# A change to a kernel

A Trainium2 kernel in Tile. Each change is traced through the code before it is run; then its result is given, and at the end why.

## The inputs

From the reference program:

~~~python
D_MODEL = 1024
BATCH = 1
SEQ = 1024
DEPTH = 2
DEC_BATCH = 1
DEC_SEQ = 1024
PAST_LEN = 128
N_EVEN = (DEPTH + 1) // 2
N_ODD = DEPTH // 2
EPS = 1e-5
D_SSD = D_MODEL
SSD_HEAD_DIM = 64
SSD_HEADS = D_SSD // SSD_HEAD_DIM
SSD_GROUPS = 2
SSD_STATE = 64
SSD_CHUNK = 128
D_CONV = 5
CONV_CH = D_SSD + 2 * SSD_GROUPS * SSD_STATE
D_ATT = D_MODEL
DA_HEAD_DIM = 64
DA_HEADS = D_ATT // (2 * DA_HEAD_DIM)
Q_BLOCK = 128
N_BUCKETS = 32
MAX_DISTANCE = 128
IN_AB = D_SSD + CONV_CH + 2 * SSD_HEADS + 4 * D_ATT
D_AB = D_SSD + D_ATT
D_S5 = D_MODEL
S5_GROUP = 16
S5_GROUPS = D_S5 // S5_GROUP
S5_STATE = 64
IN_C = 2 * D_S5
kernel_name = 'hybrid_ssd_diffattn_s5_encoder'
_first_inputs = setup_inputs
_narrow_inputs = setup_inputs
~~~

The reference program's inputs, by name, type and shape:

~~~text
x_prompt: float32 [1, 1024, 1024]
x_sample: float32 [1, 1024, 1024]
norm_w: float32 [2, 1024]
final_norm_w: float32 [1024]
rel_bias: float32 [32, 8]
w_in_ab: float32 [1, 1024, 6432]
conv_w: float32 [1, 5, 1280]
conv_b: float32 [1, 1280]
ssd_dt_bias: float32 [1, 2, 16]
ssd_A_log: float32 [1, 2, 16]
ssd_D: float32 [1, 16]
ssd_norm_w: float32 [1, 1024]
diff_lambda: float32 [1, 4, 64]
diff_subln_w: float32 [1, 128]
w_out_ab: float32 [1, 2048, 1024]
w_in_c: float32 [1, 1024, 2048]
s5_lambda_re: float32 [1, 2, 64, 64]
s5_lambda_im: float32 [1, 2, 64, 64]
s5_log_dt: float32 [1, 2, 64]
s5_B_re: float32 [1, 64, 64, 16]
s5_B_im: float32 [1, 64, 64, 16]
s5_C_re: float32 [1, 2, 64, 16, 64]
s5_C_im: float32 [1, 2, 64, 16, 64]
s5_D: float32 [1, 1024]
w_glu: float32 [1, 1024, 1024]
b_glu: float32 [1, 1024]
w_out_c: float32 [1, 1024, 1024]
~~~

## The kernel

This version passes the check below. Parts that the changes do not touch are left out, as marked.

~~~python
import math
from contextlib import ExitStack, contextmanager
import numpy as np
import concourse.bass as bass
import concourse.bacc as bacc
import concourse.tile as tile
from concourse import mybir
from concourse.bass_utils import run_bass_kernel_spmd
from concourse.masks import make_identity
F32 = mybir.dt.float32
F32R = mybir.dt.float32r
BF16 = mybir.dt.bfloat16
I32 = mybir.dt.int32
AF = mybir.ActivationFunctionType
AL = mybir.AluOpType
AX = mybir.AxisListType
PSUM = bass.MemoryType.PSUM
DRAM = bass.MemoryType.DRAM
S = 1024
D = 1024
NT = 8
H_SSD = 16
H_ATT = 8
EPS = 1e-5
VPRIO = 1000000
EVD, EVS, EVG = 5, 6, 8
SLATE = 400
EB, ACOMB = 4, 2
HFAST = True
WB, WR, AR = 18, 3, 2
ALOD = (1, 3)
TOPL = 2048
LOD = ()
LOD = ()
GACT = 8
TENG = (0, 0)
MENG = (0, 1)
SENG = (0, 0, 0, 1, 0, 0)
MB, TB, BB, HB, XB, INK = 2, 3, 3, 3, 3, 1
Z0, X0, DT0, Q0, K0, V0, G0 = 0, 1024, 2304, 2336, 3360, 4384, 5408
BUCKET_EDGES = (8, 12, 16, 23, 32, 46, 64, 91)
def bucket_onehot():
    rel = np.arange(-1023, 1024)
    n = np.abs(rel)
    b = np.where(n < 8, n, 7 + sum((n >= e).astype(np.int64) for e in BUCKET_EDGES))
    b = b + np.where(rel > 0, 16, 0)
    oh = np.zeros((32, TOPL), np.float32)
    oh[b, np.arange(2047)] = 1.0
    return oh
class Kern:
    def __init__(self, ctx, tc, ins, outs):
        self.ctx, self.tc, self.nc = ctx, tc, tc.nc
        self.i = ins
        self.outs = outs
        self.n = 0
        self.queue = []
        self.dram = ctx.enter_context(tc.tile_pool(name="dram", bufs=1, space=DRAM))
        self.const = ctx.enter_context(tc.tile_pool(name="const", bufs=1))
        self.wp = ctx.enter_context(tc.tile_pool(name="wp", bufs=1))
        self.ap_ = ctx.enter_context(tc.tile_pool(name="actp", bufs=1))
        self.io = ctx.enter_context(tc.tile_pool(name="io", bufs=1))
        self.ps = ctx.enter_context(tc.tile_pool(name="ps", bufs=1, space=PSUM))
    def nm(self, p):
        self.n += 1
        return f"{p}_{self.n}"
    def dt_(self, shape, name, dt=F32):
        return self.dram.tile(shape, dt, tag=name, name=name)
    def ct(self, shape, name, dt=F32):
        return self.const.tile(shape, dt, tag=name, name=name)
    def psq(self):
        return self.ps.tile([128, 512], F32, tag="q", name=self.nm("q"), bufs=3)
    def psv(self):
        return self.ps.tile([128, 512], F32, tag="pv", name=self.nm("pv"), bufs=1)
    def pst(self):
        return self.ps.tile([128, 512], F32, tag="tr", name=self.nm("tr"), bufs=2)
    def psd(self):
        t = self.cur["ps"]
        return self.ps.tile([128, 512], F32, tag=t, name=self.nm(t), bufs=2)
    def hot(self):
        return self.tc.high_priority(offset=0)
    @contextmanager
    def stream(self, vec, pool=None, bufs=0):
        old = getattr(self, "cur", None)
        self.cur = dict(ps="tr" if vec else "dn", px="v" if vec else "p", ev=(pool, bufs))
        if vec:
            with self.tc.high_priority(offset=VPRIO):
                yield
        else:
            yield
        self.cur = old
    def dma(self, out, in_):
        self.nc.sync.dma_start(out=out, in_=in_)
    def mm(self, out, l, r, start, stop):
        self.nc.tensor.matmul(out, lhsT=l, rhs=r, start=start, stop=stop)
    def tt(self, out, a, b, op, eng=None):
        (eng or self.nc.vector).tensor_tensor(out=out, in0=a, in1=b, op=op)
    def stt(self, out, a, sc, b, op0, op1):
        self.nc.vector.scalar_tensor_tensor(out=out, in0=a, scalar=sc, in1=b, op0=op0, op1=op1)
    def ts(self, out, a, s1, op0, s2=None, op1=None):
        if op1 is None:
            self.nc.vector.tensor_scalar(out=out, in0=a, scalar1=s1, scalar2=None, op0=op0)
        else:
            self.nc.vector.tensor_scalar(out=out, in0=a, scalar1=s1, scalar2=s2, op0=op0, op1=op1)
    def act(self, out, in_, func=AF.Copy, **kw):
        self.nc.scalar.activation(out=out, in_=in_, func=func, **kw)
    def tp(self, out, in_, n=128):
        self.nc.tensor.transpose(out, in_, self.ident[:n, :n])
    C4 = dict(ab=2, E=3, G=2, x=2, y=4)
    def c4(self, sp, tag, shape=(128, 1024)):
        n = int(np.prod(shape[1:]))
        t = sp.tile([128, 1028 if tag == "ab" else 1024], F32, tag=tag, name=self.nm(tag), bufs=self.C4[tag])
        t = t[:shape[0], :n]
        if len(shape) == 3:
            t = t.rearrange("p (a b) -> p a b", b=shape[2])
        return t
    def rsqrt(self, pool, src, n, mul, add, extra=None, tag="rs", fast=False):
        nc = self.nc
        tag = self.cur["px"] + tag
        x = pool.tile([128, n], F32, tag=tag + "x", name=self.nm("rsx"), bufs=2)
        i_ = pool.tile([128, n], I32, tag=tag + "i", name=self.nm("rsi"), bufs=2)
        y = pool.tile([128, n], F32, tag=tag + "y", name=self.nm("rsy"), bufs=2)
        u = pool.tile([128, n], F32, tag=tag + "u", name=self.nm("rsu"), bufs=2)
        if extra is None:
            self.ts(x, src, mul, AL.mult, add, AL.add)
        else:
            self.stt(x, src, mul, extra, AL.mult, AL.add)
        self.ts(i_, x.bitcast(I32), 1, AL.logical_shift_right)
        self.ts(y.bitcast(I32), i_, -1, AL.mult, 0x5F3759DF, AL.add)
        if not fast:
            g = nc.gpsimd
            for _ in range(3):
                self.tt(u, y, y, AL.mult, g)
                self.tt(u, u, x, AL.mult, g)
                g.tensor_scalar(out=u, in0=u, scalar1=-0.5, scalar2=1.5, op0=AL.mult, op1=AL.add)
                self.tt(y, y, u, AL.mult, g)
            return y
        self.ts(x, x, -0.5, AL.mult)
        for _ in range(3):
            if n == 1:
                self.stt(u, y, x, y, AL.mult, AL.mult)
            else:
                self.tt(u, y, y, AL.mult)
                self.tt(u, u, x, AL.mult)
            self.stt(y, u, 1.5, y, AL.add, AL.mult)
        return y
    def setup(self):
# ... lines 147 to 149 left out
        def mask(name, cm, pat, base):
            t = self.ct([128, 128], name)
            nc.gpsimd.affine_select(out=t, in_=self.ones, pattern=[[pat, 128]], channel_multiplier=cm,
                                    base=base, compare_op=AL.is_ge, fill=0.0)
            return t
# ... lines 155 to 159 left out
        with nc.allow_non_contiguous_dma(reason="small"):
# ... lines 161 to 166 left out
            self.dma(self.snw, i["ssd_norm_w"][0].rearrange("(b p) -> p b", p=128))
            self.cb = self.ct([128, 10], "cb")
            self.dma(self.cb, i["conv_b"][0].rearrange("(b p) -> p b", p=128))
            self.gb = self.ct([128, 8], "gb")
            self.dma(self.gb, i["b_glu"][0].rearrange("(b p) -> p b", p=128))
        self.ts(self.cw, self.cw, 0.5, AL.mult)
        self.ts(self.cb, self.cb, 0.5, AL.mult)
        self.ts(self.gb, self.gb, 0.5, AL.mult)
        self.subw = self.ct([128, 1], "subw")
        with nc.allow_non_contiguous_dma(reason="small"):
# ... lines 177 to 186 left out
        with self.tc.tile_pool(name="lam", bufs=1) as p:
            lq = p.tile([128, 4, 64], F32, tag="lq", name="lq")
            self.dma(lq, i["diff_lambda"].rearrange("o a b -> o (a b)").to_broadcast([128, 256]))
            pr = p.tile([128, 2, 64], F32, tag="pr", name="lpr")
            self.tt(pr, lq[:, 0::2, :], lq[:, 1::2, :], AL.mult)
            sm = p.tile([128, 2], F32, tag="sm", name="lsm")
# ... lines 193 to 197 left out
    def setup_bias(self, pool):
        nc = self.nc
        oh = pool.tile([32, TOPL], F32, tag="oh", name="oh")
        self.dma(oh, self.i["onehot"])
        rb = pool.tile([32, 8], F32, tag="rb", name="rb")
        self.dma(rb, self.i["rel_bias"])
        bh = pool.tile([8, TOPL], F32, tag="bh", name="bh")
# ... lines 205 to 215 left out
    def tick(self):
        if self.queue:
            self.queue.pop(0)()
    def load_w(self, w, c0, k0=0):
        hi, lo = [], []
        for k in range(8):
            raw = self.wp.tile([128, 512], F32, tag="raw", name=self.nm("raw"), bufs=WR)
            self.dma(raw, w[k0 + k * 128:k0 + k * 128 + 128, c0:c0 + 512])
            h = self.wp.tile([128, 512], F32R, tag="whl", name=self.nm("wh"), bufs=WB)
            l = self.wp.tile([128, 512], F32R, tag="whl", name=self.nm("wl"), bufs=WB)
            self.act(h, raw)
            self.tt(l, raw, h.bitcast(F32), AL.subtract, None if k in LOD else self.nc.gpsimd)
            hi.append(h)
            lo.append(l)
        return hi, lo
    def slots(self):
        return [[None, None], [None, None]]
    def slot(self):
        return tuple(self.ap_.tile([128, 4, 512], F32R, tag="act", name=self.nm("ac"), bufs=8)
                     for _ in range(2))
    def load_half(self, sl, th, hf):
        for kq in range(2):
            a = sl[kq][hf] = self.slot()
            for k in range(4):
                raw = self.wp.tile([128, 512], F32, tag="ar", name=self.nm("ar"), bufs=AR)
                self.dma(raw, th[hf][4 * kq + k])
                self.act(a[0][:, k, :], raw)
                self.tt(a[1][:, k, :], raw, a[0][:, k, :].bitcast(F32), AL.subtract,
                        None if k in ALOD else self.nc.gpsimd)
    def load_slots(self, th):
        sl = self.slots()
        for hf in range(2):
            self.load_half(sl, th, hf)
        return sl
    def store_T(self, th, t, kq, f):
        c = slice((t % 4) * 128, (t % 4) * 128 + 128)
        self.dma(th[t // 4][4 * kq:4 * kq + 4, :, c].rearrange("k p t -> p k t"), f)
    def mm_fm(self, out, sl, w, cb, hf):
        hi, lo = w
        c = slice(cb * 128, cb * 128 + 128)
        for k in range(8):
            ah, al = sl[k // 4][hf]
            wh, wl = hi[k][:, c], lo[k][:, c]
            self.mm(out, wh, ah[:, k % 4, :], k == 0, False)
            self.mm(out, wh, al[:, k % 4, :], False, False)
            self.mm(out, wl, ah[:, k % 4, :], False, k == 7)
    def mm_tm(self, out, sl, w, t):
        hi, lo = w
        c = slice((t % 4) * 128, (t % 4) * 128 + 128)
        for k in range(8):
            ah, al = sl[k // 4][t // 4]
            wh, wl = hi[k], lo[k]
            self.mm(out, ah[:, k % 4, c], wh, k == 0, False)
            self.mm(out, ah[:, k % 4, c], wl, False, False)
            self.mm(out, al[:, k % 4, c], wh, False, k == 7)
    def tr_split(self, src, kq, hi, lo, cols):
        p = self.pst().rearrange("p (k t) -> p k t", t=128)
        for k in range(4):
            self.tp(p[:, k, :], src[:, (kq * 4 + k) * 128:(kq * 4 + k) * 128 + 128])
        self.split(p, hi[:, :, cols], lo[:, :, cols])
    def split(self, p, hi, lo, scale=1.0):
        self.act(hi, p, AF.Copy, scale=scale)
        if isinstance(scale, float) and scale == 1.0:
            self.tt(lo, p, hi.bitcast(F32), AL.subtract)
        else:
            self.stt(lo, p, scale, hi.bitcast(F32), AL.mult, AL.subtract)
    def sumsq(self, x, acc, j=None):
        if j is None:
            j = self.io.tile([128, x.free_size()], BF16, tag=self.cur["px"] + "junk", name=self.nm("junk"), bufs=1)
        self.act(j, x, AF.Square, accum_out=acc)
    def small(self, n, tag="sm"):
        return self.io.tile([128, n], F32, tag=self.cur["px"] + tag, name=self.nm(tag), bufs=4)
    def tr_split2(self, src, hi, lo, cols, scale=1.0, wcol=None, ps=None):
        p = (ps or self.psd)().rearrange("p (k t) -> p k t", t=128)
        for k in range(4):
            self.tp(p[:, k, :], src[:, k * 128:k * 128 + 128])
        if wcol is None:
            self.split(p, hi[:, :, cols], lo[:, :, cols], scale)
        else:
            q = src.rearrange("p (k t) -> p k t", t=128)
            self.tt(q, p, wcol.unsqueeze(2).to_broadcast([128, 4, 128]), AL.mult)
            self.act(hi[:, :, cols], q)
            self.tt(lo[:, :, cols], q, hi[:, :, cols].bitcast(F32), AL.subtract, self.nc.gpsimd)
    def norm_first(self, sl, x, nw, p):
        wb = p.tile([128, 1024], F32, tag="wb", name="wb", bufs=1)
        self.dma(wb, nw.unsqueeze(0).to_broadcast([128, 1024]))
        jk = p.tile([128, 1024], BF16, tag="jk", name="jk", bufs=1)
        for hf in range(2):
            a = [self.slot(), self.slot()]
            sl[0][hf], sl[1][hf] = a
            xt = p.tile([128, 4, 1024], F32, tag="xt", name=self.nm("xt"), bufs=2)
            ss = p.tile([128, 4], F32, tag="ss", name=self.nm("ss"), bufs=2)
# ... lines 308 to 312 left out
            for t in range(4):
                for kq in range(2):
# ... lines 315 to 320 left out
                    self.split(q, a[kq][0][:, :, o], a[kq][1][:, :, o])
    def norm_rows(self, sl, rows, nw, r, ps=None):
        x = {}
        def load(t):
            x[t] = [self.ev(), self.ev()]
            for kq in range(2):
                self.dma(x[t][kq], rows(t)[:, kq * 512:kq * 512 + 512])
        def scale(t):
            for kq in range(2):
                self.ts(x[t][kq], x[t][kq], r(t), AL.mult)
        def one(t):
            hf, c = t // 4, slice((t % 4) * 128, (t % 4) * 128 + 128)
            if t % 4 == 0:
                sl[0][hf], sl[1][hf] = self.slot(), self.slot()
            for kq in range(2):
                self.tr_split2(x[t][kq], sl[kq][hf][0], sl[kq][hf][1], c, wcol=nw[:, 4 * kq:4 * kq + 4], ps=ps)
        def first(t):
            with self.tc.high_priority(offset=VPRIO):
                if t == 0:
                    load(t)
                    scale(t)
                if t < 7:
                    load(t + 1)
                one(t)
                if t < 7:
                    scale(t + 1)
        return [lambda t=t: first(t) for t in range(8)]
    def ev(self, dt=F32):
        pool, bufs = self.cur["ev"]
        return pool.tile([128, 512], dt, tag="ev", name=self.nm("ev"), bufs=bufs)
    def silu2(self, p, out):
        th = self.ev()
        self.act(th, p, AF.Tanh, scale=0.5)
        self.stt(out, th, 1.0, p, AL.add, AL.mult)
    def scratch(self, s):
# ... lines 356 to 359 left out
        for nb in range(2):
            for n in ("v", "g", "z"):
                d[n, nb] = self.dt_([8, 128, 512], f"{n}{s}_{nb}")
        for b in range(11):
            d["xr", b] = self.dt_([128, 1024], f"xr{s}_{b}")
        for a in range(2):
            d["u", a] = self.dt_([1024, 512], f"u{s}_{a}")
        for nb in range(2):
            d["x2", nb] = self.dt_([8, 128, 512], f"x2{s}_{nb}")
        d["xs"] = self.dt_([8, 128, 8, 128], f"xs{s}")
        for n in ("ys", "ya", "hg", "yc"):
            d[n] = [self.dt_([8, 128, 512], f"{n}{s}_{hf}") for hf in range(2)]
        d["acs"] = self.dt_([2, 8, 16, 128], f"acs{s}")
        for c in range(7):
            d["hb", c] = self.dt_([128, 512], f"hb{s}_{c}")
# ... lines 375 to 385 left out
        for blk in (2, 0, 1):
# ... lines 387 to 400 left out
    def conv(self, s, d, sp, x):
        dtT = x["dtT"] = self.c4(sp, "y", (32, 1024))
        self.dma(dtT, d["xr", 10][0:32])
        for b in (8, 9, 0, 1, 2, 3, 4, 5, 6, 7):
# ... lines 405 to 416 left out
            else:
                n = "BT" if b == 8 else "CT"
                o = x[n] = sp.tile([128, 1024], F32, tag=n, name=self.nm(n), bufs=1)
                oT = x["B"] = sp.tile([128, 8, 128], F32, tag="Bt", name=self.nm("Bt"), bufs=1) if b == 8 else x["B"]
# ... lines 421 to 431 left out
    def proj_qk(self, s, sl, d):
        w = self.i["w_in_ab"][0]
        for which, c0 in (("q", Q0), ("k", K0)):
            for blk in range(2):
                ww = self.load_w(w, c0 + blk * 512)
                for cb in range(4):
                    h = blk * 4 + cb
                    for hf in range(2):
# ... lines 440 to 447 left out
                        yield 5.2
    def proj_tm(self, s, sl, d, which, c0, nxt=None):
        w = self.i["w_in_ab"][0]
        for nb in range(2):
# ... lines 452 to 466 left out
    def ssd_dt(self, x, d, sp):
        nc = self.nc
        SH = (128, 2, 8, 16)
        def t(n, shape=SH):
            return sp.tile(list(shape), F32, tag="dt_" + n, name=self.nm(n), bufs=1)
# ... lines 472 to 485 left out
        self.act(ef, ef, AF.Exp, scale=-1.0)
# ... lines 487 to 501 left out
        def sums(lf, lb):
            p = self.pst()
            for dr, l in ((0, lf), (1, lb)):
                self.mm(p[:, dr * 128:dr * 128 + 128], l, a[:, dr].rearrange("p c h -> p (c h)"), True, True)
            return p[:, 0:256]
# ... lines 507 to 526 left out
    def load_x(self, d, c, sp):
        xc = self.c4(sp, "x", (128, 16, 64))
        self.dma(xc.rearrange("p h e -> p (h e)"), d["xs"][c].rearrange("p b e -> p (b e)"))
        return xc
    def ssd_state(self, x, xc, c, dr, sp):
        xw = self.c4(sp, "y", (128, 16, 64))
        self.tt(xw, xc, x["w"][:, dr, c].unsqueeze(2).to_broadcast([128, 16, 64]), AL.mult)
        p = self.pst()
        for g in range(2):
            self.mm(p[64 * g:64 * g + 64, :], x["B"][:, c, 64 * g:64 * g + 64],
                    xw[:, 8 * g:8 * g + 8, :], True, True)
        return p
    def ssd(self, s, x, d, sp):
# ... lines 540 to 542 left out
        for c in range(7, 0, -1):
# ... lines 544 to 546 left out
            Hn = sp.tile([128, 8, 64], F32, tag="Hf", name=self.nm("Hb"), bufs=2)
# ... lines 548 to 557 left out
        for c in range(8):
            xc = self.load_x(d, c, sp)
            ct = slice(c * 128, c * 128 + 128)
            M = []
            for g in range(2):
                hs = slice(8 * g, 8 * g + 8)
                gr = slice(64 * g, 64 * g + 64)
                AB = []
# ... lines 566 to 570 left out
                E = AB[1]
# ... lines 572 to 578 left out
                P = sp.tile([128, 2, 128], F32, tag="P", name=self.nm("P"), bufs=1)
                self.tt(P[:, 0, :], cb[:, 0:128], self.UI, AL.mult)
                self.tt(P[:, 1, :], cb[:, 0:128], self.LI, AL.mult)
                G = []
# ... lines 583 to 599 left out
            if c < 7:
                Hbc = sp.tile([128, 8, 64], F32, tag="Hbl", name=self.nm("Hbl"), bufs=1)
# ... lines 602 to 624 left out
            if c < 7:
                p = self.ssd_state(x, xc, c, 0, sp)
                pv = p.rearrange("p (h e) -> p h e", e=64)
                Hn = sp.tile([128, 8, 64], F32, tag="Hf", name=self.nm("Hf"), bufs=2)
# ... lines 629 to 642 left out
    def ssd_out(self, ys, c, yf, zt, sp):
# ... lines 644 to 647 left out
        for kq in range(2):
            f = sp.tile([128, 4, 128], F32, tag="yf", name=self.nm("yf"), bufs=2)
# ... lines 650 to 657 left out
    def head(self, s, h, d, hp):
        nc = self.nc
        nb, hc = h // 4, slice((h % 4) * 128, (h % 4) * 128 + 128)
        Kt = {}
        for m in (1, 0):
            Kt[m] = hp.tile([128, 1024], F32R, tag="K", name=self.nm("K"), bufs=3)
# ... lines 664 to 671 left out
        V = {}
        for q in range(2):
            vr = hp.tile([128, 4, 128], F32, tag="Vr", name=self.nm("Vr"), bufs=1)
            self.dma(vr, d["v", nb][q * 4:q * 4 + 4, :, hc].rearrange("k p e -> p k e"))
            for n in ("vh", "vl"):
                V[n, q] = hp.tile([128, 4, 128], F32R, tag="V", name=self.nm("V"), bufs=4)
            VENG = nc.gpsimd
            VENG.tensor_copy(out=V["vh", q], in_=vr)
            self.tt(V["vl", q], vr, V["vh", q].bitcast(F32), AL.subtract, VENG)
        s0 = hp.tile([128, 8], F32, tag="s0", name=self.nm("s0"), bufs=2)
        for half in range(2):
            oall = hp.tile([128, 4, 128], F32, tag="oall", name=self.nm("oall"), bufs=2)
            ssq = hp.tile([128, 4], F32, tag="ssq", name=self.nm("ssq"), bufs=2)
            gt = hp.tile([128, 4, 128], F32, tag="gt", name=self.nm("gt"), bufs=2)
            w0 = 512 if half == 0 else 0
            Tb = hp.tile([128, 1408], F32, tag=f"Tb{half}", name=self.nm("Tb"), bufs=1)
            self.dma(Tb, bass.AP(tensor=tk.tensor, offset=tk.offset + 127 + w0, ap=[[TOPL - 1, 128], [1, 1408]]))
            self.dma(gt, d["g", nb][half * 4:half * 4 + 4, :, hc].rearrange("k p e -> p k e"))
            for blk in range(2):
                b = half * 2 + blk
                qc = slice(b * 256, b * 256 + 256)
                Q = []
                for m in range(2):
                    q = hp.tile([128, 256], F32R, tag=f"Q{m}", name=self.nm("Q"), bufs=2)
# ... lines 696 to 699 left out
                Ql = hp.tile([128, 256], F32R, tag="Ql", name=self.nm("Ql"), bufs=2)
                self.dma(Ql.bitcast(F32), d["q", h][1, :, qc])
                wT = {}
                for q in range(2):
                    for n in ("h", "l"):
                        wT[n, q] = hp.tile([128, 4, 256], F32R, tag="wT", name=self.nm("wT"), bufs=4)
                for t2 in range(2):
                    t = b * 2 + t2
                    cq = slice(t2 * 128, t2 * 128 + 128)
                    E = []
                    st = hp.tile([128, 8], F32, tag="st", name=self.nm("st"), bufs=4)
                    for m in (1, 0):
                        mr = slice(64 * m, 64 * m + 64)
                        e = hp.tile([128, 1024], F32, tag="e", name=self.nm("e"), bufs=EB)
# ... lines 714 to 747 left out
                oT = hp.tile([128, 256], F32, tag="oT", name=self.nm("oT"), bufs=1)
# ... lines 749 to 759 left out
    def head_out(self, ya, h, half, oall, ssq, s0, gt, hp):
        s2 = hp.tile([128, 4], F32, tag="s2", name=self.nm("s2"), bufs=2)
# ... lines 762 to 767 left out
        py = self.psv()
        for t4 in range(4):
            self.tp(py[:, t4 * 128:t4 * 128 + 128], oall[:, t4, :])
        f = oall.rearrange("p a b -> p (a b)")
        self.act(f, py, AF.Copy, scale=self.subw)
        self.dma(ya[half][h], f)
    def flush(self):
        if self.pending is not None:
            next(self.pending, None)
    def out0(self, s, d, part, x, sl1=None):
        sl = self.load_slots(d[("ys", "ya")[part]])
        if part == 1:
            ss = self.io.tile([128, 2, 8], F32, tag="oss", name=self.nm("oss"), bufs=2)
# ... lines 781 to 783 left out
        for nb in range(2):
            c = slice(nb * 512, nb * 512 + 512)
            ww = self.load_w(self.i["w_out_ab"][0], nb * 512, part * 1024)
            for t in range(8):
# ... lines 788 to 798 left out
                if nb == 1:
                    if t % 4 == 3:
                        h = slice(t - 3, t + 1)
                        self.tt(ss[:, 0, h], ss[:, 0, h], ss[:, 1, h], AL.add)
                        r[t // 4] = self.rsqrt(self.io, ss[:, 0, h], 4, 1.0 / D, EPS, tag="or", fast=True)
                    if t >= 5:
                        nxt.pop(0)()
        if part == 1:
            self.queue += nxt
    def s5_setup(self, p):
        nc, i = self.nc, self.i
        def t(n, shape, dt=F32, bufs=1):
            return p.tile(list(shape), dt, tag="m_" + n, name=self.nm(n), bufs=bufs)
# ... lines 812 to 827 left out
        def v():
            k[0] += 1
            return t(f"v{k[0]}", (128, 64))
        mag, th, r, n = v(), v(), v(), v()
# ... lines 832 to 834 left out
        MG = 12582912.0
# ... lines 836 to 846 left out
        def poly(out, co):
            self.ts(out, q2, co[0], AL.mult)
            for c in co[1:]:
                self.stt(out, out, c, q2, AL.add, AL.mult)
# ... lines 851 to 854 left out
        for _ in range(2):
# ... lines 856 to 886 left out
        for _ in range(2):
# ... lines 888 to 951 left out
        NP = 4
        for q in range(32 // NP):
# ... lines 954 to 997 left out
            for qq in range(NP // 2):
# ... lines 999 to 1010 left out
                if qi % 8 == 0:
                    KA = t("KA", (128, 8, 240), bufs=2)
                KS = KA[:, qi % 8]
# ... lines 1014 to 1029 left out
    def proj_1(self, s, d, sl):
        for blk in range(4):
            ww = self.load_w(self.i["w_in_c"][0], blk * 512)
            for t in range(8):
                p = self.psd()
                o = self.ev()
                if blk < 2:
                    self.mm_tm(p, sl, ww, t)
                    self.act(o, p)
                    self.dma(d["u", blk][t * 128:t * 128 + 128], o)
                else:
                    hf, cb = t // 4, t % 4
                    self.mm_fm(p, sl, ww, cb, hf)
                    th = self.ev()
                    self.act(th, p, AF.Tanh, scale=0.5)
                    nat = lambda ap: ap.rearrange("p (c t) -> p c t", t=8)
                    self.stt(o.rearrange("p (t c) -> p c t", t=8), nat(th), 1.0, nat(p), AL.add, AL.mult)
                    self.dma(d["zT", (blk - 2) * 4 + cb][:, :, hf * 64:hf * 64 + 64],
                             o.rearrange("p (t c) -> p t c", t=8))
                self.tick()
    def s5_turns(self, p):
        self.TAB = self.dt_([128, 32, 2, 2, 128], "TAB")
        for g8 in range(8):
            eng = self.nc.gpsimd if TENG[g8 % 2] else self.nc.vector
            T = p.tile([128, 2, 8, 128], F32, tag=f"tab{g8 % 2}", name=self.nm("tab"), bufs=2)
            tmp = p.tile([128, 2, 8, 64], F32, tag=f"tmp{g8 % 2}", name=self.nm("tmp"), bufs=1)
            for x in range(2):
                self.act(T[:, x, :, 0], self.w8[x][:, 8 * g8:8 * g8 + 8])
            n = 1
            while n < 128:
                wr, wi = (T[:, x, :, n - 1].unsqueeze(2).to_broadcast([128, 8, n]) for x in range(2))
                br, bi = T[:, 0, :, 0:n], T[:, 1, :, 0:n]
                u, v = tmp[:, 0, :, 0:n], tmp[:, 1, :, 0:n]
                orr, oi = T[:, 0, :, n:2 * n], T[:, 1, :, n:2 * n]
                self.tt(u, bi, wi, AL.mult, eng)
                self.tt(orr, br, wr, AL.mult, eng)
                self.tt(orr, orr, u, AL.subtract, eng)
                self.tt(v, bi, wr, AL.mult, eng)
                self.tt(oi, br, wi, AL.mult, eng)
                self.tt(oi, oi, v, AL.add, eng)
                n *= 2
            p0 = 16 * (g8 // 4) + 8 * (g8 % 2)
            for x in range(2):
                self.dma(self.TAB[:, p0:p0 + 8, x, (g8 // 2) % 2, :], T[:, x])
    def s5_in(self, a, q, d, sp):
        u = sp.tile([128, 16, 8, 16], F32, tag="u", name=self.nm("u"), bufs=2)
        rows = d["u", a].rearrange("(c t) (g f) -> t c g f", t=8, g=2)
        for t in range(8):
            if t % 2 == 0:
                r2 = self.ev()
            r = r2[:, t % 2 * 256:t % 2 * 256 + 256]
            self.dma(r.rearrange("p (g f) -> p g f", g=2), rows[t][:, :, q * 128:q * 128 + 128])
            self.act(u[:, :, t, :], r.rearrange("p (g c) -> p g c", c=16))
        return u.rearrange("p g t c -> p g (t c)")
    def s5_turn(self, U, xs):
        for x in xs:
            p = self.pst()
            for k in range(4):
                self.tp(p[:, k * 128:k * 128 + 128], U[:, 4 * x + k, :])
            self.act(U[:, 4 * x:4 * x + 4, :].rearrange("p g x -> p (g x)"), p)
    def s5_pair(self, pg, k, U, sp):
        nc = self.nc
        mi = sp.tile([128, 4, 128], F32, tag="mi", name=self.nm("mi"), bufs=MB)
        self.dma(mi, self.MIN[pg // 2][:, pg % 2])
        tab = sp.tile([128, 2, 2, 128], F32, tag="tab", name=self.nm("tab"), bufs=TB)
        self.dma(tab, self.TAB[:, pg])
        p = self.pst()
        for x in range(4):
            self.mm(p[:, x * 128:x * 128 + 128], mi[:, x, :], U[:, 8 * (x // 2) + k, :], True, True)
        b = sp.tile([128, 2, 2, 128], F32, tag="b", name=self.nm("b"), bufs=BB)
        m = sp.tile([128, 2, 2, 128], F32, tag="m", name=self.nm("m"), bufs=BB)
        cs, sn = (tab[:, x].unsqueeze(2).to_broadcast([128, 2, 2, 128]) for x in range(2))
        G, E = nc.gpsimd, SENG
        e = lambda i: G if E[i] else None
        pv = p.rearrange("p (x c) -> p x c", c=128)
        bv = b.rearrange("p g r c -> p (g r) c")
        self.act(bv[0:64], pv[0:64])
        self.act(bv[64:128], pv[64:128, :, ::-1])
        self.tt(m, b, sn, AL.mult, e(0))
        self.tt(b, b, cs, AL.mult, e(1))
        self.tt(b[:, :, 0], b[:, :, 0], m[:, :, 1], AL.add, e(2))
        self.tt(b[:, :, 1], b[:, :, 1], m[:, :, 0], AL.subtract, e(2))
        for gp in range(2):
            g = 32 * (pg // 16) + 16 * gp + pg % 16
            r8 = self.r8[:, g:g + 1].to_broadcast([128, 128])
            for x in range(2):
                nc.vector.tensor_tensor_scan(out=m[:, gp, x], data0=r8, data1=b[:, gp, x], initial=0.0,
                                             op0=AL.mult, op1=AL.add)
        self.tt(b, m, sn, AL.mult, e(3))
        self.tt(m, m, cs, AL.mult, e(4))
        self.tt(m[:, :, 0], m[:, :, 0], b[:, :, 1], AL.subtract, e(5))
        self.tt(m[:, :, 1], m[:, :, 1], b[:, :, 0], AL.add, e(5))
        X = self.X[pg % len(self.X)]
        mv, Xv = (t.rearrange("p g r c -> p (g r) c") for t in (m, X))
        self.act(Xv[0:64, :, 1:128], mv[0:64, :, 0:127])
        self.act(Xv[64:128, :, 0:127], mv[64:128, :, 126::-1])
        return X
    def s5_unit(self, a, q, U, d, sp, between):
        hq = [sp.tile([128, 8, 128], F32, tag="hq", name=self.nm("hq"), bufs=HB) for _ in range(2)]
        for k in range(8):
            gi = q * 8 + k
            pg = a * 16 + gi
            X = self.s5_pair(pg, k, U, sp)
            if k % 4 == 0:
                ps = [self.psq(), self.psq()]
            mo = sp.tile([128, 4, 128], F32, tag="mo", name=self.nm("mo"), bufs=MB)
            self.dma(mo, self.MOUT[pg // 4][:, pg % 4])
            tm = sp.tile([128, 2, 128], F32, tag="tm", name=self.nm("tm"), bufs=MB)
            self.dma(tm, self.T[a][gi])
            for gp in range(2):
                o = ps[gp].rearrange("p (t k c) -> p k t c", t=8, k=4)[:, k % 4]
                self.mm(o, U[:, 8 * gp + k, :], tm[:, gp, :], True, False)
                for ri in range(2):
                    self.mm(o, X[:, gp, ri, :], mo[:, 2 * gp + ri, :], False, ri == 1)
            if k % 4 == 3:
                for gp in range(2):
                    w = self.ev()
                    self.act(w, ps[gp], AF.Square, scale=math.sqrt(0.044715))
                    self.stt(w, w, 1.0, ps[gp], AL.add, AL.mult)
                    self.act(w, w, AF.Tanh, scale=math.sqrt(2.0 / math.pi))
                    self.stt(hq[gp][:, :, (k - 3) * 16:(k + 1) * 16], w.rearrange("p (t f) -> p t f", t=8), 1.0,
                             ps[gp].rearrange("p (t f) -> p t f", t=8), AL.add, AL.mult)
            for f in between.pop(k, ()):
                f()
        def late(gp, hf):
            kf = a * 4 + gp * 2 + q
            p = self.pst()
            for t4 in range(4):
                self.tp(p[:, t4 * 128:t4 * 128 + 128], hq[gp][:, hf * 4 + t4, :])
            f = self.ev()
            self.act(f, p, AF.Copy, scale=0.5)
            self.dma(d["hg"][hf][kf], f)
        return [lambda gp=gp, hf=hf: late(gp, hf) for gp in range(2) for hf in range(2)]
    def s5(self, d, sp):
        self.X = [sp.tile([128, 2, 2, 128], F32, tag=f"X{x}", name=self.nm("X"), bufs=1) for x in range(XB)]
        for X in self.X:
            self.nc.gpsimd.memset(X[0:64, :, :, 0], 0.0)
            self.nc.gpsimd.memset(X[64:128, :, :, 127], 0.0)
        U = self.s5_in(0, 0, d, sp)
        self.s5_turn(U, range(4))
        late = []
        for un in range(4):
            nxt = []
            between = {1 + i: [f] for i, f in enumerate(late)}
            if un < 3:
                between.setdefault(INK, []).append(lambda: nxt.append(self.s5_in((un + 1) // 2, (un + 1) % 2, d, sp)))
                for x in range(4):
                    between.setdefault(4 + x, []).append(lambda x=x: self.s5_turn(nxt[0], [x]))
            late = self.s5_unit(un // 2, un % 2, U, d, sp, between)
            if nxt:
                U = nxt[0]
        for f in late:
            f()
    def glu(self, s, d, big=None):
        sl = self.load_slots(d["hg"])
        sy = None
        if big:
            sy = [[tuple(big.tile([128, 4, 512], F32R, tag="yc", name=self.nm("yc"), bufs=8) for _ in range(2))
                   for _ in range(2)] for _ in range(2)]
        g = self.nc.gpsimd
        for nb in range(2):
            ww = self.load_w(self.i["w_glu"][0], nb * 512)
            for t in range(8):
                hf, cb = t // 4, t % 4
                kf = nb * 4 + cb
                hh, hl = (a[:, cb, :].bitcast(F32) for a in sl[nb][hf])
                y, z, th = self.ev(), self.ev(), self.ev()
                self.dma(z, d["zT", kf][:, hf * 4:hf * 4 + 4, :].rearrange("p t c -> p (t c)"))
                self.tt(y, hh, hl, AL.add, g)
                self.tt(y, y, z, AL.mult, g)
                p = self.psd()
                self.mm_fm(p, sl, ww, cb, hf)
                self.act(th, p, AF.Tanh, scale=0.5, bias=self.gb[:, kf:kf + 1])
                self.stt(y, th, 1.0, y, AL.add, AL.mult)
                if big:
                    self.split(y, sy[nb][hf][0][:, cb, :], sy[nb][hf][1][:, cb, :], 0.25)
                else:
                    self.act(y, y, AF.Copy, scale=0.25)
                    self.dma(d["yc"][hf][kf], y)
        return sy
    def keep(self):
        a = [self.ap_.tile([128, 4, 512], F32, tag="act", name=self.nm("kp"), bufs=8) for _ in range(5)]
        r = [t[:, j, :] for t in a for j in range(4)]
        return r[0:8], r[8:16], r[16:18]
    def out1(self, s, d, out, sl=None, keep=None):
        sl = sl or self.load_slots(d["yc"])
        rows = d["x1"].rearrange("(c t) f -> t c f", t=8)
        orow = out.rearrange("(c t) f -> t c f", t=8)
        ss = self.io.tile([128, 8, 2], F32, tag="fss", name=self.nm("fss"), bufs=2)
        fw = []
        for nb in range(2):
            c = slice(nb * 512, nb * 512 + 512)
            ww = self.load_w(self.i["w_out_c"][0], nb * 512)
            if nb == 1:
                for x in range(2):
                    fw.append(keep[2][x] if keep else self.ev())
                    self.dma(fw[x], self.i["final_norm_w"][x * 512:x * 512 + 512].unsqueeze(0)
                             .to_broadcast([128, 512]))
# ... lines 1228 to 1248 left out
    def result(g):
        while True:
            try:
                next(g)
            except StopIteration as e:
                return e.value
    @staticmethod
    def drain(g):
        for _ in g:
            pass
    def run(self):
        tc = self.tc
        xs = [self.i["x_prompt"][0], self.i["x_sample"][0]]
        d = [self.scratch(0), self.scratch(1)]
        def work(name, side="left"):
            return tc.tile_pool(name=name, bufs=1, side=side, reuse_waits="tile")
        def D0(s, sl, nxt=None):
            self.proj_fm(s, sl, d[s])
            for which, c0 in (("z", Z0), ("qk", 0), ("v", V0), ("g", G0)):
                if which == "qk":
                    self.drain(self.proj_qk(s, sl, d[s]))
                else:
                    self.proj_tm(s, sl, d[s], which, c0, nxt if which == "g" else None)
            self.queue += nxt or []
        @contextmanager
        def P(bufs, pool):
            with self.stream(False, pool, bufs):
                yield
        def V(name, f, bufs=0):
            with self.stream(True), work(name) as sp:
                self.cur["ev"] = (sp, bufs)
                f(sp)
        def ST(sp):
            self.setup_bias(sp)
        def MS(sp):
            self.drain(self.s5_setup(sp))
        def SS(s):
            def f(sp):
                x = {}
                self.drain(self.conv(s, d[s], sp, x))
                self.ssd_dt(x, d[s], sp)
                self.drain(self.ssd(s, x, d[s], sp))
            return f
        def HH(s):
            def f(sp):
                self.pending = None
                for h in range(8):
                    self.drain(self.head(s, h, d[s], sp))
                self.flush()
                self.flush()
            return f
        def S5(s):
            def f(sp):
                self.s5(d[s], sp)
            return f
        rx = self.ct([128, 8], "rx")
        def NR(sp):
            ss = sp.tile([128, 8], F32, tag="ss", name="ss1", bufs=1)
            for t in range(8):
                xt = sp.tile([128, 1024], F32, tag="x", name=self.nm("xt"), bufs=3)
                jk = sp.tile([128, 1024], BF16, tag="jk", name=self.nm("jk"), bufs=1)
                self.dma(xt, xs[1][t * 128:t * 128 + 128, :])
                self.sumsq(xt, ss[:, t:t + 1], jk)
            self.nc.vector.tensor_copy(out=rx, in_=self.rsqrt(sp, ss, 8, 1.0 / D, EPS, fast=True))
        def NF(sp):
            self.norm_first(sl0, xs[0], self.i["norm_w"][0], sp)
# ... lines 1315 to 1318 left out
        with tc.high_priority(offset=-SLATE):
# ... lines 1320 to 1351 left out
def build(nc, names_shapes, out_shapes):
    ins = {n: nc.dram_tensor(f"in_{n}_dram", sh, F32, kind="ExternalInput").ap() for n, sh in names_shapes}
    outs = [nc.dram_tensor(f"out_{i}_dram", sh, F32, kind="ExternalOutput").ap()
            for i, sh in enumerate(out_shapes)]
    with tile.TileContext(nc, schedule_with_timeline_sim=True) as tc:
        with ExitStack() as ctx:
            k = Kern(ctx, tc, ins, [o[0] for o in outs])
            k.run()
    return k
def kernel(**inputs):
    nc = bacc.Bacc("TRN2", target_bir_lowering=False, num_devices=1)
    arrays = {n: np.ascontiguousarray(a) for n, a in inputs.items()}
    arrays["onehot"] = bucket_onehot()
    build(nc, [(n, a.shape) for n, a in arrays.items()], [(1, S, D), (1, S, D)])
    nc.finalize()
    r = run_bass_kernel_spmd(nc, [{f"in_{n}_dram": a for n, a in arrays.items()}], core_ids=[0])
    return r.results[0]["out_0_dram"], r.results[0]["out_1_dram"]
~~~

## The check

Each version is built for the chip and then run in the instruction-level simulator with its race detector on. The run must end, and the outputs must be finite and agree with the reference within bounds. A version can fail by a data race, a semaphore race, a deadlock, NaN or inf, wrong values, a read of memory that it has not written, or a refusal by the build. The simulator fills memory that was never written with NaN and refuses most reads of bytes that still belong to an earlier tile. Tile gives a tile its slot at its first write; tiles of one tag take their slots in the order in which the code first writes them, while other ready work may be reordered; a deadlock over slots is found when the kernel is built.

## Change 1, to the kernel above

~~~diff
--- before.py
+++ after.py
@@ -36,7 +36,7 @@
 TENG = (0, 0)
 MENG = (0, 1)
 SENG = (0, 0, 0, 1, 0, 0)
-MB, TB, BB, HB, XB, INK = 2, 3, 3, 3, 3, 1
+MB, TB, BB, XB, INK = 2, 3, 3, 3, 1
 Z0, X0, DT0, Q0, K0, V0, G0 = 0, 1024, 2304, 2336, 3360, 4384, 5408
 BUCKET_EDGES = (8, 12, 16, 23, 32, 46, 64, 91)
 def bucket_onehot():
@@ -168,7 +168,8 @@
             self.cb = self.ct([128, 10], "cb")
             self.dma(self.cb, i["conv_b"][0].rearrange("(b p) -> p b", p=128))
             self.gb = self.ct([128, 8], "gb")
-            self.dma(self.gb, i["b_glu"][0].rearrange("(b p) -> p b", p=128))
+            for c in range(16):
+                self.dma(self.gb[8 * c:8 * c + 8], i["b_glu"][0].rearrange("(b i c) -> c i b", i=8, c=16)[c])
         self.ts(self.cw, self.cw, 0.5, AL.mult)
         self.ts(self.cb, self.cb, 0.5, AL.mult)
         self.ts(self.gb, self.gb, 0.5, AL.mult)
@@ -216,15 +217,22 @@
     def tick(self):
         if self.queue:
             self.queue.pop(0)()
-    def load_w(self, w, c0, k0=0):
+    def load_w(self, w, c0, k0=0, rows=False, cols=False):
         hi, lo = [], []
         for k in range(8):
             raw = self.wp.tile([128, 512], F32, tag="raw", name=self.nm("raw"), bufs=WR)
-            self.dma(raw, w[k0 + k * 128:k0 + k * 128 + 128, c0:c0 + 512])
+            r = w[k0 + k * 128:k0 + k * 128 + 128, c0:c0 + 512]
+            if rows:
+                r = bass.AP(tensor=r.tensor, offset=r.offset, ap=[[r.ap[0][0], 16], [16 * r.ap[0][0], 8], [1, 512]])
+            self.dma(raw, r)
             h = self.wp.tile([128, 512], F32R, tag="whl", name=self.nm("wh"), bufs=WB)
             l = self.wp.tile([128, 512], F32R, tag="whl", name=self.nm("wl"), bufs=WB)
-            self.act(h, raw)
-            self.tt(l, raw, h.bitcast(F32), AL.subtract, None if k in LOD else self.nc.gpsimd)
+            hv, lv, hr = h, l, h.bitcast(F32)
+            if cols:
+                raw = raw.rearrange("p (b i c) -> p b c i", i=8, c=16)
+                hv, lv, hr = (x.rearrange("p (b c i) -> p b c i", i=8, c=16) for x in (hv, lv, hr))
+            self.act(hv, raw)
+            self.tt(lv, raw, hr, AL.subtract, None if k in LOD else self.nc.gpsimd)
             hi.append(h)
             lo.append(l)
         return hi, lo
@@ -238,7 +246,8 @@
             a = sl[kq][hf] = self.slot()
             for k in range(4):
                 raw = self.wp.tile([128, 512], F32, tag="ar", name=self.nm("ar"), bufs=AR)
-                self.dma(raw, th[hf][4 * kq + k])
+                src = th[hf][4 * kq + k]
+                self.dma(raw if len(src.shape) == 2 else raw.rearrange("p (t x) -> p t x", x=128), src)
                 self.act(a[0][:, k, :], raw)
                 self.tt(a[1][:, k, :], raw, a[0][:, k, :].bitcast(F32), AL.subtract,
                         None if k in ALOD else self.nc.gpsimd)
@@ -362,12 +371,15 @@
                 d[n, nb] = self.dt_([8, 128, 512], f"{n}{s}_{nb}")
         for b in range(11):
             d["xr", b] = self.dt_([128, 1024], f"xr{s}_{b}")
-        for a in range(2):
-            d["u", a] = self.dt_([1024, 512], f"u{s}_{a}")
+        for b in range(8):
+            d["u", b] = self.dt_([8, 16, 8, 128], f"u{s}_{b}")
+            d["hT", b] = self.dt_([8, 16, 8, 128], f"hT{s}_{b}")
+        d["hg"] = [[d["hT", b].rearrange("t c i x -> (c i) t x")[:, 4 * hf:4 * hf + 4, :] for b in range(8)]
+                   for hf in range(2)]
         for nb in range(2):
             d["x2", nb] = self.dt_([8, 128, 512], f"x2{s}_{nb}")
         d["xs"] = self.dt_([8, 128, 8, 128], f"xs{s}")
-        for n in ("ys", "ya", "hg", "yc"):
+        for n in ("ys", "ya", "yc"):
             d[n] = [self.dt_([8, 128, 512], f"{n}{s}_{hf}") for hf in range(2)]
         d["acs"] = self.dt_([2, 8, 16, 128], f"acs{s}")
         for c in range(7):
@@ -801,7 +813,7 @@
                         h = slice(t - 3, t + 1)
                         self.tt(ss[:, 0, h], ss[:, 0, h], ss[:, 1, h], AL.add)
                         r[t // 4] = self.rsqrt(self.io, ss[:, 0, h], 4, 1.0 / D, EPS, tag="or", fast=True)
-                    if t >= 5:
+                    if t >= 4:
                         nxt.pop(0)()
         if part == 1:
             self.queue += nxt
@@ -1028,24 +1040,24 @@
                     self.dma(self.T[a][:, tt * 16:tt * 16 + 16, gp, :],
                              Kd[g0:g0 + 16, :, (7 - tt) * 16:(7 - tt) * 16 + 128])
     def proj_1(self, s, d, sl):
+        nat = lambda ap: ap.rearrange("p (c t) -> p c t", t=8)
         for blk in range(4):
-            ww = self.load_w(self.i["w_in_c"][0], blk * 512)
+            ww = self.load_w(self.i["w_in_c"][0], blk * 512, cols=True)
             for t in range(8):
+                hf, cb = t // 4, t % 4
                 p = self.psd()
+                self.mm_fm(p, sl, ww, cb, hf)
                 o = self.ev()
+                ov = o.rearrange("p (t c) -> p c t", t=8)
                 if blk < 2:
-                    self.mm_tm(p, sl, ww, t)
-                    self.act(o, p)
-                    self.dma(d["u", blk][t * 128:t * 128 + 128], o)
+                    self.act(ov, nat(p))
+                    dst = d["u", blk * 4 + cb].rearrange("t c i x -> (c i) t x")
                 else:
-                    hf, cb = t // 4, t % 4
-                    self.mm_fm(p, sl, ww, cb, hf)
                     th = self.ev()
                     self.act(th, p, AF.Tanh, scale=0.5)
-                    nat = lambda ap: ap.rearrange("p (c t) -> p c t", t=8)
-                    self.stt(o.rearrange("p (t c) -> p c t", t=8), nat(th), 1.0, nat(p), AL.add, AL.mult)
-                    self.dma(d["zT", (blk - 2) * 4 + cb][:, :, hf * 64:hf * 64 + 64],
-                             o.rearrange("p (t c) -> p t c", t=8))
+                    self.stt(ov, nat(th), 1.0, nat(p), AL.add, AL.mult)
+                    dst = d["zT", (blk - 2) * 4 + cb]
+                self.dma(dst[:, :, hf * 64:hf * 64 + 64], o.rearrange("p (t c) -> p t c", t=8))
                 self.tick()
     def s5_turns(self, p):
         self.TAB = self.dt_([128, 32, 2, 2, 128], "TAB")
@@ -1072,21 +1084,10 @@
             for x in range(2):
                 self.dma(self.TAB[:, p0:p0 + 8, x, (g8 // 2) % 2, :], T[:, x])
     def s5_in(self, a, q, d, sp):
-        u = sp.tile([128, 16, 8, 16], F32, tag="u", name=self.nm("u"), bufs=2)
-        rows = d["u", a].rearrange("(c t) (g f) -> t c g f", t=8, g=2)
-        for t in range(8):
-            if t % 2 == 0:
-                r2 = self.ev()
-            r = r2[:, t % 2 * 256:t % 2 * 256 + 256]
-            self.dma(r.rearrange("p (g f) -> p g f", g=2), rows[t][:, :, q * 128:q * 128 + 128])
-            self.act(u[:, :, t, :], r.rearrange("p (g c) -> p g c", c=16))
-        return u.rearrange("p g t c -> p g (t c)")
-    def s5_turn(self, U, xs):
-        for x in xs:
-            p = self.pst()
-            for k in range(4):
-                self.tp(p[:, k * 128:k * 128 + 128], U[:, 4 * x + k, :])
-            self.act(U[:, 4 * x:4 * x + 4, :].rearrange("p g x -> p (g x)"), p)
+        u = sp.tile([128, 16, 128], F32, tag="u", name=self.nm("u"), bufs=2)
+        for gp in range(2):
+            self.dma(u[:, 8 * gp:8 * gp + 8, :], d["u", a * 4 + gp * 2 + q].rearrange("t c i x -> (t c) i x"))
+        return u
     def s5_pair(self, pg, k, U, sp):
         nc = self.nc
         mi = sp.tile([128, 4, 128], F32, tag="mi", name=self.nm("mi"), bufs=MB)
@@ -1125,7 +1126,6 @@
         self.act(Xv[64:128, :, 0:127], mv[64:128, :, 126::-1])
         return X
     def s5_unit(self, a, q, U, d, sp, between):
-        hq = [sp.tile([128, 8, 128], F32, tag="hq", name=self.nm("hq"), bufs=HB) for _ in range(2)]
         for k in range(8):
             gi = q * 8 + k
             pg = a * 16 + gi
@@ -1137,49 +1137,30 @@
             tm = sp.tile([128, 2, 128], F32, tag="tm", name=self.nm("tm"), bufs=MB)
             self.dma(tm, self.T[a][gi])
             for gp in range(2):
-                o = ps[gp].rearrange("p (t k c) -> p k t c", t=8, k=4)[:, k % 4]
-                self.mm(o, U[:, 8 * gp + k, :], tm[:, gp, :], True, False)
+                o = ps[gp][:, k % 4 * 128:k % 4 * 128 + 128]
+                self.mm(o, tm[:, gp, :], U[:, 8 * gp + k, :], True, False)
                 for ri in range(2):
-                    self.mm(o, X[:, gp, ri, :], mo[:, 2 * gp + ri, :], False, ri == 1)
+                    self.mm(o, mo[:, 2 * gp + ri, :], X[:, gp, ri, :], False, ri == 1)
             if k % 4 == 3:
                 for gp in range(2):
                     w = self.ev()
                     self.act(w, ps[gp], AF.Square, scale=math.sqrt(0.044715))
                     self.stt(w, w, 1.0, ps[gp], AL.add, AL.mult)
                     self.act(w, w, AF.Tanh, scale=math.sqrt(2.0 / math.pi))
-                    self.stt(hq[gp][:, :, (k - 3) * 16:(k + 1) * 16], w.rearrange("p (t f) -> p t f", t=8), 1.0,
-                             ps[gp].rearrange("p (t f) -> p t f", t=8), AL.add, AL.mult)
-            for f in between.pop(k, ()):
-                f()
-        def late(gp, hf):
-            kf = a * 4 + gp * 2 + q
-            p = self.pst()
-            for t4 in range(4):
-                self.tp(p[:, t4 * 128:t4 * 128 + 128], hq[gp][:, hf * 4 + t4, :])
-            f = self.ev()
-            self.act(f, p, AF.Copy, scale=0.5)
-            self.dma(d["hg"][hf][kf], f)
-        return [lambda gp=gp, hf=hf: late(gp, hf) for gp in range(2) for hf in range(2)]
+                    self.stt(w, w, 1.0, ps[gp], AL.add, AL.mult)
+                    self.dma(d["hT", a * 4 + gp * 2 + q].rearrange("t c i x -> (t c) i x")[:, k - 3:k + 1, :],
+                             w.rearrange("p (i x) -> p i x", x=128))
+            if k == INK:
+                between()
     def s5(self, d, sp):
         self.X = [sp.tile([128, 2, 2, 128], F32, tag=f"X{x}", name=self.nm("X"), bufs=1) for x in range(XB)]
         for X in self.X:
             self.nc.gpsimd.memset(X[0:64, :, :, 0], 0.0)
             self.nc.gpsimd.memset(X[64:128, :, :, 127], 0.0)
-        U = self.s5_in(0, 0, d, sp)
-        self.s5_turn(U, range(4))
-        late = []
+        U = [self.s5_in(0, 0, d, sp)]
         for un in range(4):
-            nxt = []
-            between = {1 + i: [f] for i, f in enumerate(late)}
-            if un < 3:
-                between.setdefault(INK, []).append(lambda: nxt.append(self.s5_in((un + 1) // 2, (un + 1) % 2, d, sp)))
-                for x in range(4):
-                    between.setdefault(4 + x, []).append(lambda x=x: self.s5_turn(nxt[0], [x]))
-            late = self.s5_unit(un // 2, un % 2, U, d, sp, between)
-            if nxt:
-                U = nxt[0]
-        for f in late:
-            f()
+            self.s5_unit(un // 2, un % 2, U[un], d, sp, lambda: un < 3 and U.append(
+                self.s5_in((un + 1) // 2, (un + 1) % 2, d, sp)))
     def glu(self, s, d, big=None):
         sl = self.load_slots(d["hg"])
         sy = None
@@ -1188,7 +1169,7 @@
                    for _ in range(2)] for _ in range(2)]
         g = self.nc.gpsimd
         for nb in range(2):
-            ww = self.load_w(self.i["w_glu"][0], nb * 512)
+            ww = self.load_w(self.i["w_glu"][0], nb * 512, rows=True, cols=True)
             for t in range(8):
                 hf, cb = t // 4, t % 4
                 kf = nb * 4 + cb
@@ -1199,12 +1180,12 @@
                 self.tt(y, y, z, AL.mult, g)
                 p = self.psd()
                 self.mm_fm(p, sl, ww, cb, hf)
-                self.act(th, p, AF.Tanh, scale=0.5, bias=self.gb[:, kf:kf + 1])
+                self.act(th, p, AF.Tanh, scale=0.25, bias=self.gb[:, kf:kf + 1])
                 self.stt(y, th, 1.0, y, AL.add, AL.mult)
                 if big:
-                    self.split(y, sy[nb][hf][0][:, cb, :], sy[nb][hf][1][:, cb, :], 0.25)
+                    self.split(y, sy[nb][hf][0][:, cb, :], sy[nb][hf][1][:, cb, :], 0.125)
                 else:
-                    self.act(y, y, AF.Copy, scale=0.25)
+                    self.act(y, y, AF.Copy, scale=0.125)
                     self.dma(d["yc"][hf][kf], y)
         return sy
     def keep(self):
@@ -1219,7 +1200,7 @@
         fw = []
         for nb in range(2):
             c = slice(nb * 512, nb * 512 + 512)
-            ww = self.load_w(self.i["w_out_c"][0], nb * 512)
+            ww = self.load_w(self.i["w_out_c"][0], nb * 512, rows=True)
             if nb == 1:
                 for x in range(2):
                     fw.append(keep[2][x] if keep else self.ev())
~~~

### Trace

1. The hunks in order.
 - `MB, TB, BB, XB, INK = 2, 3, 3, 3, 1`: drops `HB`; the other five keep their values.
 - `setup`: `gb` [128, 8] is filled by 16 DMAs of [8, 8].
 - `load_w`: gains `rows` (a three-dim DRAM AP into `raw`) and `cols` (permuted views of `raw`, `h`, `l`); tags `raw` and `whl` stay.
 - `load_half`: views `raw` as [128, 4, 128] when the source has three dims.
 - `scratch`: `u` becomes 8 tiles [8, 16, 8, 128]; new `hT` has the same shape; `hg` becomes views of `hT`.
 - `out0`: `t >= 5` becomes `t >= 4`.
 - `proj_1`: every block uses `mm_fm`, with `cols=True`.
 - `s5_in`: two DMAs; `s5_turn` is gone.
 - `s5_unit`: matmul operands swapped, `hq` and `late` gone, `w` stored to `hT`.
 - `s5`: a plain list `U` and one lambda.
 - `glu`: `rows` and `cols`, scale 0.25, and 0.125 at the end.
 - `out1`: `rows=True`.

2. Removed names. `HB` was used only for `hq`, and that line is gone. `s5_turn` and `late` have no remaining printed caller. The unpacking has five names and five values.

3. The column permutation. `raw` is read as `"p (b i c) -> p b c i"` and `h` is written as `"p (b c i) -> p b c i"`. Column b·128 + i·16 + c therefore lands at b·128 + c·8 + i. For i=1, c=0, source column 16 goes to position 8; for i=7, c=15, 127 stays 127. The residual `lv = raw - hr` uses the same (b, c, i) index order on all three operands. Is the operand too deep? `raw` has free steps 128, 1, 16 with counts 4, 16, 8, so three free dims. In `s5_pair`, `self.tt(b, m, sn, AL.mult, e(3))` already gives GpSimd a [128, 2, 2, 128] operand with a zero step in the middle, which is three free dims too. All operands are in SBUF, so the Trainium skill's ban on GpSimd touching PSUM is not met. The generator takes its tuple of old `hv, lv, hr` before rebinding.

4. The row permutation. The AP is `[[R,16],[16R,8],[1,512]]`; element (c, i) reads row c + 16i and arrives as partition 8c + i. That is the order of step 3. Does a [16, 8, 512] source against a [128, 512] destination stop the build? The unchanged `self.dma(lq, ...to_broadcast([128, 256]))` writes a [128, 4, 64] tile from a [128, 256] source, so equal shapes are not demanded, at least in the free dims. Both sides here hold 65536 elements in the same order, and the SBUF side keeps its partitions in dim 0. What remains is a modest doubt about the builder accepting a split of the leading dim; no printed line shows a refusal.

5. `proj_1`. `mm_fm` gives p[8c+i, token] for 512 tokens of half `hf`. `nat` reads token = chunk·8 + t, and `ov` writes at t·64 + chunk. The destination `"t c i x -> (c i) t x"` has steps 1024 and 128 for c and i, so they merge (8·128 = 1024). For blk=0, t=0: `u[0]`, x 0:64. For t=4: `u[0]`, x 64:128. For blk=1, t=7: `u[7]`, x 64:128. All 8 tiles are fully written. The z half uses the same formula into `zT`, whose indices (blk-2)·4+cb are unchanged.

6. `out0` and the queue. `mm_fm` for half 0 reads all four token tiles at once, where `mm_tm` read one. Are they present? Pops at t=4, 5, 6, 7 of nb=1 trace `first(0)` to `first(3)`. `scale(1)` to `scale(3)` use the statistics of tokens 0 to 3, set at t=3; `first(3)` calls `scale(4)` at t=7, after `r[1]` is set in that same iteration. In `proj_1` the ticks at t=0 to 3 trace `first(4)` to `first(7)`, before t=4 reads `sl[..][1]`. This fits exactly, provided nothing else stands ahead in `self.queue`. The body of `run` that decides this is left out, so it is not guessed at.

7. The slots behind that earlier pop. `first(0)` takes four `act` tiles of 8. The first four tiles of `load_slots` in `out0` are half 0, both `kq`; their last printed-order use is nb=1, t=3. The pop at t=4 follows it, so no release waits on a later instruction. `first(4)` comes after the loop, when half 1 is finished too. The `ev` pattern per pop (two loaded ahead, two released) is what it was, one iteration earlier; some lines of `out0` are left out.

8. `s5_in`. The old column was a·512 + gp·256 + q·128 + k·16 + c. Block a·4 + gp·2 + q with i = k is that same channel. `"t c i x -> (t c) i x"` has t step 16384 = 16·1024, so it merges, giving U[t·16+c, 8gp+k, chunk]: what the transposes formerly produced. With `u` at bufs=2, unit 1 loads U[2] at k=1 over U[0], whose readers in unit 0 are already traced. The lambda's `un` is read during its own iteration; at un=3 nothing is appended and U[3] exists from unit 2.

9. The swapped matmuls. Formerly out was `U.T @ tm`, shape [chunk, (t c)]. Now `tm.T @ U` is [(t c), chunk], and `mo.T @ X` agrees; every operand is [128, 128]. Four groups share a bank: k%4=0 writes columns 0:128, k%4=3 writes 384:512. By the Trainium skill's PSUM page, a first matmul clears the bank's bits but not its data. Each group finishes three matmuls before the next `start=True` on that bank; the two `gp` groups have separate tiles. Hence no open sum loses its bits, and the read at k%4=3 sees all 512 columns.

10. The store of `w`. Columns are (i, x) for i = k-3..k; k=3 fills i 0:4 and k=7 fills 4:8 of `hT`, partition t·16+c. Four units and two `gp` reach all 8 tiles. `w` is reused in place by ordered Tile dependencies, and its `ev` slot is held until the DMA ends.

11. `glu`. `hg[hf][b]` is [(c i), 4, 128], matching the `raw` view of `load_half` and the t-major order of `z`. Its views are built before the write, as `c4` does with its tiles. Without `late`'s 0.5, h is doubled: 0.5·0.5 = 0.25 in the Tanh, 0.25·0.5 = 0.125 at the end, in both branches. `gb[8c+i, b]` comes from b_glu[b·128+i·16+c] and is still halved after its 16 loads. `cols` permutes the output to match y, z and the bias; `rows=True` in `out1` undoes it. Each consumer of permuted channels is covered.

12. Space. `hq` (three 4 KiB slots per partition) is gone and `u` is 8 KiB per slot as before; the total cannot be formed, and no on-chip tile grew.

13. Weighing. No fault was found. Riskiest is the read of half 0 by `mm_fm` at the first trip of `proj_1`, closed by `if t >= 4:` giving four pops, given an otherwise empty queue. The second doubt is the [16, 8, 512] source DMA, supported by the `lq` load. The forecast is that the check will be passed.

Verdict before the run: it passes the check (chance of passing: 87 in 100).

### Result

The version passed the check.

## Why change 1 passed

A near version read memory that it had not written, or went out of bounds:

~~~text
RuntimeError: Attempt to read data for sbuf tensor ac_3670_19110 (id: 2646) accessed memory that's potentially conflicting with
  - ac_3547_18479 (line 242, 
~~~

From that version to this one:

~~~diff
--- before.py
+++ after.py
@@ -814,5 +814,5 @@
                         self.tt(ss[:, 0, h], ss[:, 0, h], ss[:, 1, h], AL.add)
                         r[t // 4] = self.rsqrt(self.io, ss[:, 0, h], 4, 1.0 / D, EPS, tag="or", fast=True)
-                    if t >= 5:
+                    if t >= 4:
                         nxt.pop(0)()
         if part == 1:
~~~

The riskiest point is the hand-over from `out0` to `proj_1`. By the code, `mm_fm` multiplies `ah[:, k % 4, :]`, all 512 tokens of a half, so its first trip needs token tiles 0 to 3 in the slot. `if t >= 4:` pops at t = 4, 5, 6 and 7, which traces `first(0)` to `first(3)`. The ticks after trips 0 to 3 then trace `first(4)` to `first(7)`, before t=4 reads half 1.

The near version differs only in `if t >= 5:`. Three pops write columns 0:384; the first `mm_fm` is traced before the tick that would write 384:512. Those bytes of the recycled `act` slot still belong to an earlier tile. The message names two `ac` tiles, the name that `slot` gives, one read and one conflicting; the read is likely that first `mm_fm`. By the same count, half 1 would have lacked tile 7 at t=4 (not run separately).

In the passing kernel before this change, `if t >= 5:` was enough: the u blocks came first and used `mm_tm`, which reads one token tile per trip while each tick supplied another.

The deciding rule comes from the check and the message: the simulator refuses most reads of bytes that still belong to an earlier tile, and it refused this one.

On a chip. No chip run of this version is shown, and a pass in the simulator leaves that open.

The trace in hindsight. The forecast was right. Step 6 decided it by counting four pops against `mm_fm` reading a whole half. Step 3 has a false number: "source column 16 goes to position 8"; with i=1, c=0, c·8 + i is 1. Its formula and its 127 are right, so the conclusion stands. Steps 6 and 7 rested partly on left-out lines of `run` and `out0`; the pass shows nothing ahead in the queue delayed the needed tiles. The pass also settles, for builder and simulator, step 4's doubt about the [16, 8, 512] source DMA.

To carry over. When a matmul moves from reading one token tile per trip to reading a whole half, count the queued producers traced before its first trip, and recount for the second half.
